# A change to a kernel

A Trainium2 kernel in raw Bass. Each change is traced through the code before it is run; then its result is given, and at the end why.

## The inputs

From the reference program:

~~~python
D_MODEL = 1024
BATCH = 1
SEQ = 2048
DEPTH = 1
DEC_BATCH = 8
DEC_SEQ = 8
PAST_LEN = 4096
PAGE_SIZE = 128
HEAD_DIM = 64
ATTN_WIDTH = D_MODEL // 2
N_HEADS = ATTN_WIDTH // HEAD_DIM
N_KV_HEADS = 2
Q_PER_KV = N_HEADS // N_KV_HEADS
KV_WIDTH = N_KV_HEADS * HEAD_DIM
N_IDX_HEADS = 4
IDX_DIM = 64
TOPK_MAX = 256
Q_BLOCK = 128
ROPE_THETA = 10000.0
SSM_WIDTH = D_MODEL - ATTN_WIDTH
SSM_GROUP = 16
N_SSM_GROUPS = SSM_WIDTH // SSM_GROUP
SSM_STATE = 64
DT_MIN = 1e-3
DT_MAX = 1e-1
D_FF = 4 * D_MODEL
RMS_EPS = 1e-6
NEG = -1e30
OFF_Q = 0
OFF_K = OFF_Q + ATTN_WIDTH
OFF_V = OFF_K + KV_WIDTH
OFF_QI = OFF_V + KV_WIDTH
OFF_KI = OFF_QI + N_IDX_HEADS * IDX_DIM
OFF_WI = OFF_KI + IDX_DIM
OFF_U = OFF_WI + N_IDX_HEADS
IN_WIDTH = OFF_U + SSM_WIDTH
kernel_name = 'hymba_dsa_s5_decoder_step'
~~~

The reference program's inputs, by name, type and shape:

~~~text
x_prompt: float32 [1, 2048, 1024]
x_sample: float32 [8, 8, 1024]
cache_k: float32 [1, 320, 128, 2, 64]
cache_v: float32 [1, 320, 128, 2, 64]
cache_kidx: float32 [1, 320, 128, 64]
state_ssm_re: float32 [1, 8, 32, 64]
state_ssm_im: float32 [1, 8, 32, 64]
page_table: int32 [8, 32]
norm_mix_pre: float32 [1, 1024]
w_in: float32 [1, 1024, 1604]
lambda_re: float32 [1, 32, 64]
lambda_im: float32 [1, 32, 64]
log_dt: float32 [1, 32]
b_re: float32 [1, 32, 64, 16]
b_im: float32 [1, 32, 64, 16]
c_re: float32 [1, 32, 16, 64]
c_im: float32 [1, 32, 16, 64]
d_skip: float32 [1, 512]
w_glu: float32 [1, 512, 512]
b_glu: float32 [1, 512]
w_out: float32 [1, 1024, 1024]
norm_mix_post: float32 [1, 1024]
norm_ffn_pre: float32 [1, 1024]
w_up: float32 [1, 1024, 4096]
w_down: float32 [1, 4096, 1024]
norm_ffn_post: float32 [1, 1024]
~~~

## The kernel

This version passes the check below. Parts that the changes do not touch are left out, as marked.

~~~python
from contextlib import ExitStack
import numpy as np
import concourse.bass as bass
from concourse import mybir
from concourse.alu_op_type import AluOpType as ALU
ACT = mybir.ActivationFunctionType
AX = mybir.AxisListType
F32 = mybir.dt.float32
F32R = mybir.dt.float32r
I32 = mybir.dt.int32
BF16 = mybir.dt.bfloat16
I8 = mybir.dt.int8
P = 128
D = 1024
KD = D // P
SEQ = 2048
NPT = SEQ // P
NT = NPT + 1
NTOK = NT * P
DECB, DECT = 8, 8
NS = DECB * DECT
# ... lines 22 to 31 left out
GP = G // 2
CH = 8
# ... lines 34 to 36 left out
DFF = 4096
# ... lines 38 to 41 left out
DT, MAG, TH, K1, K2, RS, RC, SIN, COS, AR, AI, DEN, CR, CI, X, Y_, W_, R8, PR, PI_, NAI = range(21)
# ... lines 43 to 53 left out
def project_inputs(nc, A, ident, out_ok, stored, par):
    with ExitStack() as ctx:
        sb = lambda n, s, d=F32: ctx.enter_context(nc.sbuf_tensor(n + "_sb1", s, d))
        sem = lambda n: ctx.enter_context(nc.semaphore(n))
        R = {n: sb(n, s) for n, s in (("kiT", [P, NTOK]), ("V", [P, NT, P]), ("wi", [P, NT, NIH]))}
# ... lines 59 to 101 left out
        with nc.Block() as block:
# ... lines 103 to 130 left out
            def _(sp):
# ... lines 132 to 166 left out
            def _(act):
# ... lines 168 to 222 left out
            def _(dve):
# ... lines 224 to 319 left out
            def _(pool):
# ... lines 321 to 340 left out
            def _(pe):
# ... lines 342 to 384 left out
        with nc.Block() as block:
            @block.gpsimd
            def _(pool):
# ... lines 388 to 390 left out
        self.eng, self.sem, self.n = eng, sem, 0
# ... lines 392 to 394 left out
    def wait(self):
        self.eng.wait_ge(self.sem, self.n)
# ... lines 397 to 408 left out
class Parameters:
    NAMES = ("lam_re", "lam_im", "log_dt", "b_re", "b_im", "c_re", "c_im", "d_skip")
    AT = (0, 5 * (NT - 4), 9 * (NT - 4), 9 * (NT - 4) + 28, 186, DECB * NPAGE)
    def __init__(self, nc, A, ctx, room):
        sb = lambda n, s, d=F32: room.enter_context(nc.sbuf_tensor(n + "_par", s, d))
        shapes = ([P, GP],) * 3 + ([P, GP, GC],) * 4 + ([GC, G],)
        self.A, self.tile = A, {n: sb(n, s) for n, s in zip(self.NAMES, shapes)}
# ... lines 416 to 422 left out
        A = self.A
# ... lines 424 to 431 left out
def state_space(nc, A, ident, fin_st, par):
    NSC = 2 * DECB
    CT, AT = (P, P, NSC), (0, P, 2 * P)
    NALL = 2 * P + NSC
    HG = GP // 2
    BT_END, W0_END, KT_END, Y = 32, 48, 56, 72
    with ExitStack() as ctx:
        sb = lambda n, s, d=F32: ctx.enter_context(nc.sbuf_tensor(n + "_sb2", s, d))
        sem = lambda n: ctx.enter_context(nc.semaphore(n))
        br, bi, cr, ci, dsk = (par.tile[n] for n in ("b_re", "b_im", "c_re", "c_im", "d_skip"))
        T = sb("T", [P, 2, GP, P])
# ... lines 443 to 450 left out
        MT = sb("MT", [P, G, CH * GC])
# ... lines 452 to 454 left out
        H = sb("H", [P, 2, GP, NALL])
# ... lines 456 to 458 left out
        U = [z.rearrange("p (j c) -> p j c", j=CH) for z in (flat(MT[:]), flat(H[:, 1])[:, 0:4096], mix[:, 4096:8192])]
# ... lines 460 to 477 left out
        with nc.Block() as block:
# ... lines 479 to 483 left out
            def _(sp):
# ... lines 485 to 509 left out
            def _(pool):
# ... lines 511 to 522 left out
            def _(act):
# ... lines 524 to 555 left out
            def _(dve):
# ... lines 557 to 599 left out
                for v in range(2):
                    gs = slice(HG * v, HG * v + HG)
                    dve.wait_ge(bank_free, Y if v else W0_END)
                    tr, ti = Tr[:, gs, :], Ti[:, gs, :]
# ... lines 604 to 652 left out
            def _(pe):
# ... lines 654 to 704 left out
        with nc.Block() as block:
            @block.gpsimd
            def _(pool):
                pool.sem_clear(range(min(s.num for s in spent), max(s.num for s in spent) + 1))
def blend(nc, A, ident, par):
    NG, NU, KQ = 4, DFF // P, 2
    ND = NU // KQ
    RING = 3
    nt = lambda g: 4 + (g == NG - 1)
# ... lines 714 to 726 left out
    ATTEND = tuple(tuple(range(4 * s, 4 * s + 4)) for s in range(4))
# ... lines 728 to 741 left out
    PPC, NC, NK, NPAIR = KC // PAGE, PAST // KC, PAST + DECT, DECB // 2
# ... lines 743 to 754 left out
    def feed_units(g):
        T = nt(g)
        out = [(("W", g, 0, i), 5.4) for i in range(T)]
        at = [(2 * i, ("W", g, 1, i), 0.0) for i in range(T)] + [(2 * i + 12, ("N", g, i), 0.0) for i in range(T)]
# ... lines 759 to 764 left out
        at = [(2 * q, ("D", g, ND - 1, q), 2.7) for q in range(T)]
# ... lines 766 to 789 left out
    for g in range(1, NG):
        assert place["A", g, n_bank(g) + 5] < place["D", g - 1, ND - 2, 0]
    feed = [u for u in plan if u[0] not in ("S", "A", "AB", *SAMPLE)]
    is_last = lambda u: u[2] == nt(u[1]) - 1 and u[3] == 0
    queued = [u for u in feed if u[0] not in "ME" or is_last(u)]
    before = {u: None for u in feed}
    before.update(zip(queued[1:], queued))
    splits_at = {u: [] for u in feed}
    feats_at = {u: [] for u in feed}
    for g in range(NG):
        if g == 0:
# ... lines 801 to 816 stand in the diff
        splits_at["U", g, 2].append(("u", g, 3))
        for m in range(ND - 2):
            splits_at["U", g, 2 * m + 2].append(("d", g, 2 * m))
            splits_at["U", g, 2 * m + 3] += [("d", g, 2 * m + 1), ("u", g, 2 * m + 4)]
            splits_at["D", g, m, 0].append(("u", g, 2 * m + 5))
        splits_at["U", g, NU - 2].append(("d", g, NU - 4))
        splits_at["U", g, NU - 1].append(("d", g, NU - 3))
        splits_at["D", g, ND - 2, 0].append(("d", g, NU - 2))
        splits_at["D", g, ND - 2, 1].append(("d", g, NU - 1))
# ... lines 826 to 832 stand in the diff
            out += [("d", g, 2 * m), ("d", g, 2 * m + 1), ("u", g, 2 * m + 4), ("u", g, 2 * m + 5)]
        return out + [("d", g, c) for c in range(NU - 4, NU)]
# ... lines 835 to 845 stand in the diff
        where = max((feed.index(at_split[o]) for o in old), default=0)
        if x == ("u", 0, 3):
            where = feed.index(("N", 0, nt(0) - 1))
# ... lines 849 to 862 stand in the diff
        if x[0] != "wo":
            kept_at[x] = ("UP" if x[0] == "u" or x[2] >= NU - 2 else "DN", x[2] % 2)
            n_kept[kept_at[x]] = kept_no[x] = n_kept.get(kept_at[x], 0) + 1
    ready_slot, ready_turn, ready_at, n_ready = {}, {}, {u: [] for u in feed}, [0] * WSLOTS
    used_at = lambda x: (("U", x[1], x[2] + (x[1] == NG - 1 and x[2] % 2 == 0)) if x[0] == "u" else ("D", x[1], x[2] // 2, nt(x[1]) - 1))
    for g in range(1, NG):
        for n, x in enumerate(stream(g)):
            z = ready_slot[x] = n % WSLOTS
            n_ready[z] += 1
            ready_turn[x] = n_ready[z]
# ... lines 873 to 879 stand in the diff
    bank_no, freed_by, n_free = {}, [], {"act": 0, "dve": 0}
    def fill(key, engine):
        bank_no[key] = len(freed_by)
        n_free[engine] += 1
        freed_by.append((engine, n_free[engine]))
    tiles_of = lambda g: range(nt(g))
# ... lines 886 to 888 left out
    both = lambda u: u[1] == NG - 1 and u[2] % 2
# ... lines 890 to 915 left out
    full_at = lambda key: bank_no[key] + 1
    nb = lambda u: 1 + both(u)
    all_up = lambda g, j: full_at(("U", g, j, int(both(("U", g, j)))))
    all_down = lambda g, m: full_at(("D", g, m, 1, nt(g) - 1))
    hid_done = lambda g, j: hid_no["U", g, j, int(both(("U", g, j)))]
    tile0 = lambda g: 4 * g
    last_tile = lambda g: tile0(g) + nt(g)
# ... lines 923 to 943 left out
    head_no, score_no, turn_no, prob_no, bank_of, n = {}, {}, {}, {}, {}, 0
# ... lines 945 to 955 left out
    tile_at = lambda s, j: next((t for t in ATTEND[s] if last_of(t) == j), None)
    for s in range(4):
        for j in range(n_bank(s) + 6):
            if (s, j) in bank_of:
                turn_no["p", *bank_of[s, j]] = m
                m += 1
            if tile_at(s, j - 4) is not None:
# ... lines 963 to 971 stand in the diff
        SIDE = 44 * KB + 256
        MAIN = 128 * KB
        KS = ctx.enter_context(nc.sbuf_tensor("KS_sb", [P, NKV, SEQ], F32R))
        R = {n: ctx.enter_context(nc.sbuf_tensor(n + "_sb", s, F32)) for n, s in (
            ("kT_s", [P, NS]), ("kiT", [P, NTOK]), ("V", [P, NPT, P]), ("wi", [P, NT, NIH]))}
# ... lines 977 to 979 left out
        at = [base]
        def place_at(n, s, d=F32, size=-1):
            t = nc.alloc_sbuf_tensor_at(n + "_b", s, d, offset=at[0])
# ... lines 983 to 990 stand in the diff
        raw = place_at("raw", [P, 4, D])
# ... lines 992 to 996 left out
        assert at[0] <= base + MAIN
        ssum, mean, root, rs = (place_at(n, [P, n_stat]) for n in ("ssum", "mean", "root", "rs"))
        newton = place_at("newton", [P, 8])
        side = at[0] + (-at[0] % 64)
        at[0] = side
# ... lines 1002 to 1008 left out
        end_s = at[0]
        at[0] = side
        qh, ql = (place_at(n, [P, NKV, QPK, P], F32R) for n in ("qh", "ql"))
        mk = place_at("mk", [P, 2, SEQ], BF16)
# ... lines 1013 to 1019 stand in the diff
        rinv = place_at("rinv", [P, NH])
        end_a = at[0]
        at[0] = side
        XS, HS = place_at("xs_both", [P, KD, P], F32R), place_at("hs", [P, 4, P], F32R)
        xs_part = lambda z: XS[:, :, NS * z:NS * z + NS]
        pairs, fold = place_at("pairs", [P, 2, P]), place_at("fold", [P, NS])
        FS = place_at("fs", [P, 2, KD, P], F32R)
        hrs = place_at("hrs", [P, 2, NS])
        accs = place_at("accs", [P, D])
        assert max(end_s, end_a, at[0]) <= base + SIDE + MAIN + 2048, (end_s - base, end_a - base, at[0] - base)
        SLOTS = 9
        assert base <= par.kic_at
        kic, at[0] = par.kic, par.kic_at + 3 * DECB * KC * 4
# ... lines 1033 to 1035 left out
        at[0] = base
        kv = place_at("kv", [P, SLOTS, 2, PPC, 2, P])
        after_kv, at[0] = at[0], base + 8 * KB
# ... lines 1039 to 1041 left out
        at[0] = after_kv
# ... lines 1043 to 1062 left out
        def dn(m, c):
            z = UP if m == ND - 1 else DN
            return z[:, c * D:(c + 1) * D], z[:, (2 + c) * D:(3 + c) * D]
        def piece(x):
            if x[1]:
                return ready[:, ready_slot[x], 0], ready[:, ready_slot[x], 1]
            return up(x[2]) if x[0] == "u" else dn(x[2] // 2, x[2] % 2)
        kept_src = lambda x: (UP if kept_at[x][0] == "UP" else DN)[:].rearrange("p (z c n) -> p z c n", z=2, c=2)[:, :, x[2] % 2]
        def hid(j, b):
            s = 2 * (j // 2 % 2) + j % 2
            if b:
# ... lines 1074 to 1084 stand in the diff
        f_in = xs[:].rearrange("p (s k q) -> p s k q", s=2, q=P)
# ... lines 1086 to 1099 stand in the diff
                    return full_at(("U", g, c - 1, "pair"))
                return all_up(g, c - 2) if c >= 2 else all_down(g - 1, ND - 1) if g else 0
            m = c // 2
            return full_at(("W", g, 1, nt(g) - 1)) if m == 0 else all_up(g, NU - 1) if m == ND - 1 else all_down(g, m - 1)
        sem = lambda n: ctx.enter_context(nc.semaphore(n + "_b"))
        pst = lambda n, s: ctx.enter_context(nc.psum_tensor(n, s, F32))
        ring = [pst(f"r{i}", [P, 512]) for i in range(RING)]
        sc = [pst(f"sc{i}", [P, 512]) for i in range(2)]
# ... lines 1108 to 1119 stand in the diff
        x_ld, gp_ld, gb_ld, x2_ld = [sem("x_ld0_"), sem("x_ld1_")], sem("gp_ld"), sem("gb_ld"), sem("x2_ld")
        x2_st, y_st = [sem(f"x2_st{i}_") for i in range(5)], [sem(f"y_st{i}_") for i in range(5)]
# ... lines 1122 to 1125 left out
        sc_full, sc_free, nmx_ok, prob_ok, tr_full, tr_free, pT_used, o_ok, mz_ok = (
            sem(x) for x in ("sc_full", "sc_free", "nmx_ok", "prob_ok", "tr_full", "tr_free", "pT_used", "o_ok", "mz_ok"))
        aT_st = [sem("aT_st0_"), sem("aT_st1_")]
        spt_ld, ss_ld, kic_ld, kv_ld = sem("spt_ld"), sem("ss_ld"), par.kic_ld, [[sem(f"kv_ld{i}_{b}_") for i in range(SLOTS)] for b in range(2)]
# ... lines 1130 to 1138 left out
        wait = lambda eng, s, v: eng.wait_ge(s, v) if v > 0 else None
# ... lines 1140 to 1149 left out
        def load_pages(eng, i, queue):
# ... lines 1151 to 1153 left out
            _, pages = nc.values_load_multi_w_load_instructions(spt[0:1, n:n + PPC], engines=(which,), min_val=0, max_val=A["kv_pages"].shape[0] - 1)
# ... lines 1155 to 1179 left out
        with nc.Block() as block:
            @block.sync
            def _(sp):
                def load_ready(x):
                    kind, g, c = x
                    n = stream(g).index(x)
                    if g == 1 and n == 0:
                        for z in n_kept:
                            sp.wait_ge(kept_st[z], 16 * n_kept[z])
                    if n < 2:
                        sp.wait_ge(ring_full, full_at(("W", g, 1, 1)))
# ... lines 1191 to 1197 stand in the diff
                        k, _, b = stream(g)[n - WSLOTS]
                        if k == "d":
                            sp.wait_ge(ring_full, all_down(g, b // 2))
                        elif g == NG - 1 and b % 2 == 0:
                            sp.wait_ge(ring_full, full_at(("U", g, b + 1, "pair")))
                        else:
                            sp.wait_ge(ring_full, all_up(g, b))
                    sp.dma_start(ready[:, ready_slot[x]].bitcast(F32), ws_d[kind][c]).then_inc(ready_ld[ready_slot[x]], 16)
# ... lines 1206 to 1237 stand in the diff
                def feed_part(u):
                    kind, g = u[0], u[1] if len(u) > 1 else 0
                    if kind == "B":
                        sp.wait_ge(aTs_st, 16)
# ... lines 1242 to 1248 stand in the diff
                    if kind == "B":
                        for i in range(2):
# ... lines 1251 to 1266 stand in the diff
                        sp.wait_ge(res_ok, t + 1)
                        sp.dma_start(x2_d[t], acc(u[2])).then_inc(x2_st[u[2]], 16)
                        if u[2] + 2 < nt(g):
                            load_x(g, u[2] + 2)
                    if kind == "U" and u[2] == 0:
                        sp.wait_ge(mixn_ok, last_tile(g))
                        sp.dma_start(gbuf[:], A["g_ffn"]).then_inc(gb_ld, 16)
                    if kind == "E" and is_last(u):
                        sp.wait_ge(ring_full, all_down(g, ND - 1))
                        if g == 0:
                            for z in range(2):
                                sp.wait_ge(kept_st["UP", z], 16 * n_kept["UP", z])
                        for i in tiles_of(g):
                            dst = UP[:, i * D:(i + 1) * D].bitcast(F32) if i < 4 else xs[:]
                            if i == 4:
                                sp.wait_ge(res_ok, last_tile(g))
                            sp.dma_start(dst, x2_d[tile0(g) + i]).then_inc(x2_ld, 16)
                    if kind == "E" and u[3] == 4:
# ... lines 1285 to 1287 left out
                        dst, src = (A["y_p"][t * P:(t + 1) * P, :], acc(i)) if t < NPT else (A["y_s"], acc(i)[0:NS, :])
                        sp.dma_start(dst, src).then_inc(y_st[i], 16)
# ... lines 1290 to 1306 left out
                def load_mask(t):
# ... lines 1308 to 1312 left out
                    sp.wait_ge(mask_st[n % 2], 16 * (n // 2 + 1))
# ... lines 1314 to 1321 stand in the diff
                        if s:
                            for i in range(2):
                                sp.wait_ge(aT_st[i], 16 * 2 * s)
# ... lines 1325 to 1372 left out
                for u in plan:
                    if u[0] in SAMPLE:
# ... lines 1375 to 1394 left out
                        if u == ("SO", NPAIR - 1, 2):
                            sp.wait_ge(aTs_ok, 4 * NPAIR)
                            sp.dma_start(A["a_d"][NPT], aTs[:]).then_inc(aTs_st, 16)
# ... lines 1398 to 1409 left out
                    elif u[0] == "Z":
                        for i in range(5):
                            sp.wait_ge(y_st[i], 16 * (NG if i < 4 else 1))
# ... lines 1413 to 1415 left out
            def _(pe):
                def bank(key):
# ... lines 1418 to 1420 left out
                        pe.wait_ge(free[engine], v)
# ... lines 1422 to 1435 stand in the diff
                        pe.wait_ge(ready_ld[ready_slot[x]], 16 * ready_turn[x])
                    else:
                        pe.wait_ge(lo_ok, split_no[x])
                    return piece(x)
                def turn_x(g, i):
                    pe.wait_ge(xn_ok, tile0(g) + i + 1)
                    for b in range(2):
                        x = bank(("N", g, i, b))
                        for a in range(4):
                            mm = pe.transpose(x[:, a * P:(a + 1) * P], acc(i)[:, (4 * b + a) * P:(4 * b + a + 1) * P], ident[:])
                        mm.then_inc(ring_full, 1)
                def go_up(g, j):
                    if j == 0:
                        pe.wait_ge(free_dve, freed_by[bank_no["N", g, nt(g) - 1, 1]][1])
                    hi, lo = weights(("u", g, j))
                    if both(("U", g, j)):
# ... lines 1452 to 1457 left out
                        mm.then_inc(ring_full, 1)
# ... lines 1459 to 1463 left out
                    mm.then_inc(ring_full, 1)
                    if both(("U", g, j)):
                        if j == 1:
                            pe.wait_ge(fold_ok, 1)
                        pe.wait_ge(free_dve, freed_by[bank_no["U", g, j, "pair"]][1])
# ... lines 1469 to 1477 left out
                def go_down(g, m, r):
                    parts = [weights(("d", g, 2 * m + c)) for c in range(KQ)]
                    pe.wait_ge(h_lo_ok, hid_done(g, 2 * m + 1))
                    for h, i in down_banks(g)[2 * r:2 * r + 2]:
                        x = bank(("D", g, m, h, i))
                        tok, col = slice(i * P, (i + 1) * P), slice(512 * h, 512 * h + 512)
                        for c in range(KQ):
                            hi, lo = parts[c]
# ... lines 1486 to 1493 left out
                        mm.then_inc(ring_full, 1)
# ... lines 1495 to 1517 left out
                    pe.matmul(sc[i % 2][:, 0:w], ql[:, kv, a, :], KS[:, kv, cols], start=False, stop=True).then_inc(sc_full, 1)
# ... lines 1519 to 1524 stand in the diff
                    pe.wait_ge(prob_ok, n + 1)
# ... lines 1526 to 1529 left out
                def values(t, h, b):
                    pe.wait_ge(tr_free, turn_no["p", t, h, b] + 1)
# ... lines 1532 to 1553 left out
                def sample_index(c):
                    rows = slice(HD * (c % 2), HD * (c % 2) + HD)
                    if c <= NC:
# ... lines 1557 to 1561 left out
                        for k in range(2):
                            for b in range(4 * k, 4 * k + 4):
                                src = kic[rows, (c // 2) % 3, b, :] if c < NC else R["kiT"][rows, SEQ + b * DECT:SEQ + (b + 1) * DECT]
# ... lines 1565 to 1658 left out
                for u in plan:
# ... lines 1660 to 1669 left out
                    elif u[0] == "N":
                        turn_x(*u[1:])
                    elif u[0] == "U":
# ... lines 1673 to 1678 left out
            def _(act):
                def split(x):
# ... lines 1681 to 1688 stand in the diff
                def feature(g, i):
                    wait(act, ring_full, all_down(g - 1, ND - 2 if i < 2 else ND - 1) if g else 0)
                    n = feat_no[g, i]
# ... lines 1692 to 1700 stand in the diff
                    act.activation(junk, acc(u[2]), ACT.Square, accum_out=ssum[:, col_of[x]:col_of[x] + 1]).then_inc(ss_ok, 1)
                def square_root(u):
# ... lines 1703 to 1706 left out
                def behind(u):
                    if u is None:
                        return
                    kind = u[0]
                    if kind == "W":
                        g, h, i = u[1:]
                        act.wait_ge(ring_full, full_at(u))
                        wait(act, y_st[i], 16 * g if i < 4 else 0)
# ... lines 1715 to 1720 stand in the diff
                            dst = X[0][:, 4 * b:4 * b + 4, i * P:(i + 1) * P] if i < 4 else xs_part(0)[:, 4 * b:4 * b + 4]
                            act.activation(dst, x[:, :, 0:P if i < 4 else NS], ACT.Copy).then_inc(x_hi_ok, 1)
                    elif kind == "U":
                        g, j = u[1:]
                        for b in range(nb(u)):
                            act.wait_ge(ring_full, full_at((*u, b)))
                            wait(act, h_lo_ok, hid_done(g, j - 2) if j >= 2 else hid_done(g - 1, NU - 1) if g else 0)
# ... lines 1728 to 1730 left out
                    elif kind == "D":
                        g, m, r = u[1:]
                        for h, i in down_banks(g)[2 * r:2 * r + 2]:
# ... lines 1734 to 1736 left out
                            act.wait_ge(ring_full, full_at(key))
# ... lines 1738 to 1742 left out
                            act.activation(dst, ring[bank_no[key] % RING][:], ACT.Copy).then_inc(free_act, 1)
                    elif kind == "F":
                        for h in range(2):
                            act.wait_ge(ring_full, full_at((*u, h)))
                            act.activation(acc(u[2])[0:NS, 512 * h:512 * h + 512], ring[bank_no[*u, h] % RING][0:NS, :],
                                           ACT.Copy).then_inc(free_act, 1)
# ... lines 1749 to 1758 left out
                def feed_part(u):
# ... lines 1760 to 1770 left out
                    elif kind == "M" and u[3] == 5:
                        act.wait_ge(res_ok, tile0(g) + u[2] + 1)
                        square_sum(u)
                    elif kind == "E" and u[3] == 0:
                        act.wait_ge(h_lo_ok, hid_done(g, NU - 1))
# ... lines 1776 to 1790 left out
                def select_part(s, p, k):
                    ts = SELECT[s]
                    if p < len(ts) and k % piece_step(p) == 0 and k // piece_step(p) < len(pieces(ts[p])):
# ... lines 1794 to 1797 left out
                        for b in range(2 * u, min(2 * u + 2, banks(t))):
                            i, w = index_bank[t, h, b], part_w(width(t), 512, b)
                            act.wait_ge(s_full, i + 1)
                            act.activation(relu[:, r % 2, 512 * (b - 2 * u):512 * (b - 2 * u) + w], sring[i % SRING][:, 0:w],
# ... lines 1802 to 1810 stand in the diff
                    m = min(4, t + 1 - 4 * b)
                    act.wait_ge(tr_full, i + 1)
                    act.activation(pT[:, j % 3, 0:m, :], tr[i % 2][:, 0:m * P].rearrange("p (k q) -> p k q", q=P),
                                   ACT.Copy).then_inc(tr_free, 1)
# ... lines 1815 to 1826 left out
                def sample_part(u):
                    if u[0] == "SQ":
                        act.wait_ge(sc_ready, 1)
                        act.activation(qiS[:].rearrange("p b h t -> p h b t"),
                                       ring[2][:, 0:NIH * NS].rearrange("p (h b t) -> p h b t", h=NIH, t=DECT), ACT.Copy).then_inc(qiS_ok, 1)
# ... lines 1832 to 1859 left out
                    elif u[0] == "SO" and u[2] == 2:
                        r = u[1]
                        act.wait_ge(st_full, (NC + 2) * (r + 1))
                        for par in range(2):
                            for b in range(2):
                                rows, tok = slice(HD * par, HD * par + HD), (2 * r + b) * DECT
                                src = ring[0][rows, b * 64:b * 64 + 64].rearrange("p (f a t) -> p f a t", a=2, t=DECT)[:, :, par, :]
# ... lines 1867 to 1894 left out
            def _(pool):
# ... lines 1896 to 1991 left out
            def _(dve):
                c = Count(dve, own)
                def split(x):
                    dve.wait_ge(hi_ok, split_no[x])
                    hi, lo = split_of(x)
                    dve.tensor_tensor(lo, raw_of(x), hi.bitcast(F32), ALU.subtract).then_inc(lo_ok, 1)
# ... lines 1998 to 2007 stand in the diff
                    if u[0] == "N":
                        g, i = u[1:]
                        for b in range(2):
                            dve.wait_ge(x_hi_ok, 2 * (tile0(g) + i) + b + 1)
                            x = ring[bank_no[*u, b] % RING][:].rearrange("p (a q) -> p a q", a=4)
                            hi, lo = [z[:, :, i * P:(i + 1) * P] for z in X] if i < 4 else [xs_part(z) for z in range(2)]
                            dve.tensor_tensor(lo[:, 4 * b:4 * b + 4], x[:, :, 0:P if i < 4 else NS], hi[:, 4 * b:4 * b + 4].bitcast(F32),
                                              ALU.subtract).then_inc(free_dve, 1)
                    elif u[0] == "D":
                        g, m, r = u[1:]
                        for h, i in down_banks(g)[2 * r:2 * r + 2]:
# ... lines 2019 to 2021 left out
                            dve.wait_ge(ring_full, full_at(key))
# ... lines 2023 to 2028 left out
                def copy_pair(u):
                    key = (*u, "pair")
                    dve.wait_ge(ring_full, full_at(key))
# ... lines 2032 to 2148 left out
                def output(t):
                    dve.wait_ge(prob_ok, head_no[t, NH - 1] + 1)
                    c.step(dve.reciprocal(rinv[:], rsum[:, t % 2, :]))
                    dve.wait_ge(pT_used, prob_no[t, NH - 1, banks(t) - 1] + 1)
# ... lines 2153 to 2158 stand in the diff
                        if t < 2:
                            dve.wait_ge(mz_ok, 3)
# ... lines 2161 to 2174 left out
                def attend_step(s, j):
                    if (s, j + ahead(s)) in bank_of:
# ... lines 2177 to 2182 stand in the diff
                    c.step(dve.tensor_tensor(x, x, partner, ALU.add))
                def sample_search(n):
# ... lines 2185 to 2188 left out
                    else:
                        b = BITS - n
                        dve.wait_ge(scount_ok, n)
                        c.step(dve.scalar_tensor_tensor(out=sboth[:, 0:1], in0=scount[:, 1:2], scalar=2.0, in1=scount[:, 0:1],
                                                        op0=ALU.mult, op1=ALU.subtract))
# ... lines 2194 to 2298 left out
def hybrid_layer(nc, A):
    A = dict(A)
    A["u_d"] = nc.dram_tensor("u_d", (NTOK, G * GC), F32).ap()
    for n in ("qh_d", "ql_d"):
        A[n] = nc.dram_tensor(n, (NT, P, 4, P), F32).ap()
    for n in ("kh_d", "kl_d"):
        A[n] = nc.dram_tensor(n, (P, NTOK), F32).ap()
# ... lines 2306 to 2309 left out
    A["a_d"] = nc.dram_tensor("a_d", (NT, P, 4, P), F32).ap()
    A["so_d"] = nc.dram_tensor("so_d", (NT, P, 4, P), F32).ap()
# ... lines 2312 to 2316 left out
    with ExitStack() as ctx:
        ident = ctx.enter_context(nc.sbuf_tensor("ident_sb", [P, P], F32))
        ident_ld, stored, fin_st, *out_ok = (ctx.enter_context(nc.semaphore(n)) for n in ("ident_ld", "stored", "fin_st", "out_ok0", "out_ok1"))
        with nc.Block() as block:
            @block.sync
            def _(sp):
# ... lines 2323 to 2390 left out
~~~

## The check

Each version is built for the chip and then run in the instruction-level simulator with its race detector on. The run must end, and the outputs must be finite and agree with the reference within bounds. A version can fail by a data race, a semaphore race, a deadlock, NaN or inf, wrong values, a read of memory that it has not written, or a refusal by the build. The simulator fills memory that was never written with NaN and refuses most reads of bytes that still belong to an earlier tile.

## Change 1, to the kernel above

~~~diff
--- before.py
+++ after.py
@@ -801,16 +801,13 @@
             splits_at["B",] += [("wo", 0, 0, k) for k in range(8)]
             feats_at["B",] += [(0, 0), (0, 1)]
         else:
-            at = [("D", g - 1, ND - 2, 2), ("D", g - 1, ND - 2, 3), ("D", g - 1, ND - 1, 0), ("D", g - 1, ND - 1, 1)]
-            for k in range(8):
-                splits_at[at[k // 2]].append(("wo", g, 0, k))
             feats_at["D", g - 1, ND - 1, 2].append((g, 0))
             feats_at["D", g - 1, ND - 1, 3].append((g, 1))
         for i in range(2, nt(g)):
             feats_at["W", g, 0, i - 2].append((g, i))
-        splits_at["W", g, 1, 0] += [("wo", g, 1, k) for k in range(8)]
         if g:
             continue
+        splits_at["W", g, 1, 0] += [("wo", g, 1, k) for k in range(8)]
         splits_at["W", g, 1, 1].append(("u", g, 0))
         splits_at["W", g, 1, 2].append(("u", g, 1))
         splits_at["U", g, 1].append(("u", g, 2))
@@ -826,7 +823,7 @@
     splits = [x for u in feed for x in splits_at[u]]
     split_no = {x: n + 1 for n, x in enumerate(splits)}
     feats = [x for u in feed for x in feats_at[u]]
-    feat_no = {x: 2 * n for n, x in enumerate(feats)}
+    feat_no = {x: n for n, x in enumerate(feats)}
     def stream(g):
         out = [("u", g, j) for j in range(4)]
         for m in range(ND - 2):
@@ -835,11 +832,11 @@
     slot_of, turn_of, behind_of, loads_at = {}, {}, {}, {u: [] for u in feed}
     at_split = {x: u for u in feed for x in splits_at[u]}
     holder = {}
-    for x in [("wo", g, h, k) for g in range(NG) for h in range(2) for k in range(8)]:
-        slot_of[x], turn_of[x] = x[3], 2 * x[1] + x[2] + 1
+    for x in [("wo", 0, h, k) for h in range(2) for k in range(8)]:
+        slot_of[x], turn_of[x] = x[3], x[2] + 1
     for n, x in enumerate(stream(0)):
-        slot_of[x], turn_of[x] = n % 4, n // 4 + 1
-    for x in [("wo", 0, h, k) for h in range(2) for k in range(8)] + stream(0) + [("wo", 1, 0, k) for k in range(8)]:
+        slot_of[x], turn_of[x] = n % 4, 2 + n // 4 + 1
+    for x in [("wo", 0, h, k) for h in range(2) for k in range(8)] + stream(0):
         mine = (x[3],) if x[0] == "wo" else (2 * slot_of[x], 2 * slot_of[x] + 1)
         old = [holder[s] for s in mine if s in holder]
         behind_of[x] = max((split_no[o] for o in old), default=0)
@@ -849,14 +846,6 @@
         loads_at[feed[where]].append(x)
         for s in mine:
             holder[s] = x
-    for g in range(1, NG):
-        for k in range(8):
-            if g > 1:
-                behind_of["wo", g, 0, k] = 0
-                loads_at["U", g - 1, NU - 1 if k < 4 else NU - 1].append(("wo", g, 0, k))
-        for k in range(8):
-            behind_of["wo", g, 1, k] = split_no["wo", g, 0, k]
-            loads_at[at_split["wo", g, 0, k]].append(("wo", g, 1, k))
     WSLOTS = 6
     kept_at, kept_no, n_kept = {}, {}, {}
     for x in splits:
@@ -873,7 +862,7 @@
             if n < 4:
                 where = ("W", g, 1, 2)
             elif n < WSLOTS:
-                where = ("W", g, 1, 3) if n == 4 else ("N", g, nt(g) - 1)
+                where = ("N", g, nt(g) - 1)
             else:
                 where = feed[feed.index(used_at(stream(g)[n - WSLOTS])) + 1]
             ready_at[where].append(x)
@@ -963,9 +952,12 @@
                 turn_no["o", tile_at(s, j - 4)] = m
                 m += 1
     head_at = {n: x for x, n in head_no.items()}
+    output_at = {turn_no["o", t]: t for t in range(NPT)}
     last_bank = lambda n: turn_no["p", *head_at[n], banks(head_at[n][0]) - 1]
     x2_d = nc.dram_tensor("x2_d", (NT, P, D), F32).ap()
     m_d = nc.dram_tensor("m_d", (NPT, P, SEQ), BF16).ap()
+    wo_d = nc.dram_tensor("wo_d", (2, P, 2, KD, 512), F32).ap()
+    a2_d = nc.dram_tensor("a2_d", (NPT, P, 2, 4, P), F32).ap()
     ws_d = {k: nc.dram_tensor("ws_" + k, (NU, P, 2, D), F32).ap() for k in "ud"}
     with ExitStack() as ctx:
         KB = 1024
@@ -983,8 +975,10 @@
             n = size if size >= 0 else int(np.prod(s[1:])) * (2 if d == BF16 else 4)
             at[0] += n + -n % 32
             return t
+        x_both = nc.alloc_sbuf_tensor_at("x_both_b", [P, 2, KD, 512], F32R, offset=at[0])
         X = [place_at(f"x_{n}", [P, KD, 512], F32R) for n in ("hi", "lo")]
         H = place_at("h", [P, 8 * 512], F32R)
+        KEPT = 3
         ready = nc.alloc_sbuf_tensor_at("ready_b", [P, WSLOTS, 2, D], F32R, offset=at[0])
         DN = place_at("dn", [P, 8 * 512], F32R)
         UP = place_at("up", [P, 4 * D], F32R)
@@ -1013,7 +1007,7 @@
         prob = place_at("prob", [P, 2, SEQ])
         pT = place_at("pT", [P, 3, 4, P])
         o = place_at("o", [P, NH, HD])
-        aT = place_at("aT", [P, 2, 4, P])
+        aT = place_at("aT", [P, 2, 4, P], F32R)
         mx = place_at("mx", [P, 2, 4])
         nmx = place_at("nmx", [P, 2])
         rsum = place_at("rsum", [P, 2, NH])
@@ -1074,11 +1068,14 @@
                 return HS[:, s - 1:s + 1, 0:NS], HS[:, s - 1:s + 1, NS:P]
             z = H[:].rearrange("p (a t) -> p a t", t=512)
             return z[:, s], z[:, 4 + s]
-        def feat(i):
-            if i == 4:
-                return FS[:, 0], FS[:, 1]
-            z = (DN if i < 2 else H)[:].rearrange("p (i x k q) -> p i x k q", i=2, x=2, q=P)
-            return z[:, i % 2, 0], z[:, i % 2, 1]
+        def feat_both(i):
+            return FS[:] if i == 4 else (DN if i < 2 else H)[:].rearrange("p (i x k q) -> p i x k q", i=2, x=2, q=P)[:, i % 2]
+        feat = lambda i: (feat_both(i)[:, 0], feat_both(i)[:, 1])
+        kept_out = ready[:, 4:6].rearrange("p s z n -> p (s z) n")[:, 0:KEPT].rearrange("p k (z n) -> p z k n", z=2)
+        def out_weights(g, h, k):
+            if g and h and k < KEPT:
+                return kept_out[:, 0, k], kept_out[:, 1, k]
+            return X[0][:, k], X[1][:, k]
         raw_of = lambda x: raw[:].rearrange("p a (b n) -> p (a b) n", b=2)[:, slot_of[x]] if x[0] == "wo" else raw[:, slot_of[x]]
         g_pre = raw[:, 3, :]
         x_in = lambda i: (xs[:] if i % 2 else part[:].rearrange("p a n -> p (a n)"))
@@ -1086,14 +1083,12 @@
         junk = hr[:].rearrange("p a n -> p (a n)")
         def split_of(x):
             if x[0] == "wo":
-                return X[0][:, x[3]], X[1][:, x[3]]
+                return out_weights(0, x[2], x[3])
             return piece(x)
         def split_after(x):
             kind, g = x[0], x[1]
             if kind == "wo":
-                if x[2]:
-                    return full_at(("W", g, 0, nt(g) - 1))
-                return all_up(g - 1, NU - 1) if g else 0
+                return full_at(("W", g, 0, nt(g) - 1)) if x[2] else 0
             c = x[2]
             if kind == "u":
                 if g == NG - 1 and c >= 2 and c % 2 == 0:
@@ -1108,12 +1103,13 @@
         tr = [pst(f"tr{i}", [P, 512]) for i in range(2)]
         po = pst("po", [P, NH, HD])
         sring = [*sc, *tr]
-        raw_ld, wo_ld = [sem(f"raw_ld{i}_") for i in range(4)], [sem(f"wo_ld{i}_") for i in range(8)]
+        raw_ld = [sem(f"raw_ld{i}_") for i in range(8)]
         ready_ld = [sem(f"ready_ld{i}_") for i in range(WSLOTS)]
         kept_st = {z: sem(f"kept_st_{z[0]}{z[1]}") for z in n_kept}
         hi_ok, lo_ok, ring_full, free_act, free_dve = (sem(x) for x in ("hi_ok", "lo_ok", "ring_full", "free_act", "free_dve"))
         free = {"act": free_act, "dve": free_dve}
         f_ld, f_hi, f_lo = [sem("f_ld0_"), sem("f_ld1_")], sem("f_hi"), sem("f_lo")
+        fa_ld, aT_lo_ok, wo_st = [sem("fa_ld0_"), sem("fa_ld1_")], sem("aT_lo_ok"), sem("wo_st")
         sq_ok, h_hi_ok, h_lo_ok, add_pool, fold_ok = (sem(x) for x in ("sq_ok", "h_hi_ok", "h_lo_ok", "add_pool", "fold_ok"))
         ss_ok, mean_ok, root_ok, rs_ok, newt = (sem(x) for x in ("ss_ok", "mean_ok", "root_ok", "rs_ok", "newt"))
         mixn_ok, res_ok, xn_ok, x_hi_ok, yn_ok, y_ok = (sem(x) for x in ("mixn_ok", "res_ok", "xn_ok", "x_hi_ok", "yn_ok", "y_ok"))
@@ -1191,7 +1187,7 @@
                     elif n < 4:
                         sp.wait_ge(y_ok, tile0(g))
                     elif n < WSLOTS:
-                        sp.wait_ge(lo_ok, split_no["wo", g, 1, 3 if n == 4 else 7])
+                        sp.wait_ge(ring_full, full_at(("W", g, 1, nt(g) - 1)))
                         if n == 5:
                             sp.wait_ge(xn_ok, last_tile(g))
                     else:
@@ -1206,32 +1202,59 @@
                 def keep(x):
                     sp.wait_ge(lo_ok, split_no[x])
                     sp.dma_start(ws_d[x[0]][x[2]], kept_src(x).bitcast(F32)).then_inc(kept_st[kept_at[x]], 16)
+                def keep_out(x):
+                    sp.wait_ge(lo_ok, split_no[x])
+                    sp.dma_start(wo_d[x[2], :, :, x[3]], x_both[:, :, x[3]].bitcast(F32)).then_inc(wo_st, 16)
+                def load_out(g, h):
+                    if h == 0:
+                        if g == 1:
+                            sp.wait_ge(wo_st, 16 * 16)
+                            sp.wait_ge(lo_ok, split_no["d", 0, NU - 1])
+                        sp.wait_ge(ring_full, all_up(g - 1, NU - 1))
+                        for n, k in enumerate((0, KD // 2)):
+                            sp.dma_start(x_both[:, :, k:k + KD // 2].bitcast(F32), wo_d[0, :, :, k:k + KD // 2]).then_inc(raw_ld[2 * n + 1], 16)
+                        for z in range(2):
+                            sp.dma_start(kept_out[:, z].bitcast(F32), wo_d[1, :, z, 0:KEPT]).then_inc(raw_ld[5], 16)
+                    else:
+                        sp.wait_ge(ring_full, full_at(("W", g, 0, nt(g) - 1)))
+                        sp.dma_start(x_both[:, :, KEPT:KD].bitcast(F32), wo_d[1, :, :, KEPT:KD]).then_inc(raw_ld[7], 16)
                 def load(x):
                     wait(sp, lo_ok, behind_of[x])
                     kind, g = x[0], x[1]
                     if kind == "wo":
-                        if g > 1 and x[2] == 0:
-                            sp.wait_ge(ring_full, all_up(g - 1, NU - 2 if x[3] < 4 else NU - 1))
                         src = A["w_out"][x[3], :, 512 * x[2]:512 * x[2] + 512]
-                        sp.dma_start(raw_of(x), src).then_inc(wo_ld[slot_of[x]], 16)
+                        sp.dma_start(raw_of(x), src).then_inc(raw_ld[slot_of[x]], 16)
                     else:
                         if x[2] == 3 and kind == "u":
                             sp.wait_ge(xn_ok, last_tile(g))
-                        sp.dma_start(raw_of(x), A["w_up" if kind == "u" else "w_down"][x[2]]).then_inc(raw_ld[slot_of[x]], 16)
+                        sp.dma_start(raw_of(x), A["w_up" if kind == "u" else "w_down"][x[2]]).then_inc(raw_ld[2 * slot_of[x]], 16)
                 def load_features(g, i):
-                    t = tile0(g) + i
-                    sp.wait_ge(aT_st[t % 2], 16 * (t // 2 + 1)) if t < NPT else sp.wait_ge(aT_st[1], 16 * (NPT // 2))
+                    t, n = tile0(g) + i, feat_no[g, i]
                     if i == 0:
                         wait(sp, res_ok, tile0(g))
-                    for k, name in enumerate(("a_d", "so_d")):
-                        wait(sp, f_lo, feat_no[g, i] + k - 1)
-                        sp.dma_start(f_in[:, k], A[name][t]).then_inc(f_ld[k], 16)
+                    wait(sp, f_lo, n - 1)
+                    sp.dma_start(f_in[:, n % 2], A["so_d"][t]).then_inc(f_ld[n % 2], 16)
+                    if i == 4:
+                        sp.wait_ge(f_lo, n)
+                        sp.dma_start(f_in[:, 1 - n % 2], A["a_d"][t]).then_inc(f_ld[1 - n % 2], 16)
+                def load_attended(g, i):
+                    t, n = tile0(g) + i, feat_no[g, i]
+                    if i == 4:
+                        return
+                    sp.wait_ge(aT_st[t % 2], 16 * (t // 2 + 1))
+                    if g == 1 and i < 2:
+                        for z in range(2):
+                            sp.wait_ge(kept_st["DN", z], 16 * n_kept["DN", z])
+                    if g:
+                        sp.wait_ge(ring_full, all_down(g - 1, ND - 2 if i < 2 else ND - 1))
+                    wait(sp, fa_ld[n % 2], 16 * (n // 2))
+                    sp.dma_start(feat_both(i)[:, :, 0:4].bitcast(F32), a2_d[t]).then_inc(fa_ld[n % 2], 16)
                 def load_x(g, i):
                     t = tile0(g) + i
                     if i == 0:
                         wait(sp, add_pool, adds_of[g - 1] if g else 0)
                     elif i == 1:
-                        sp.wait_ge(f_lo, 2 * last_tile(g))
+                        sp.wait_ge(f_lo, last_tile(g) + (g == NG - 1))
                     else:
                         sp.wait_ge(res_ok, t - 1)
                     sp.dma_start(x_in(i), A["x_all"][t * P:(t + 1) * P, :]).then_inc(x_ld[i % 2], 16)
@@ -1242,7 +1265,9 @@
                     for x in loads_at[u]:
                         load(x)
                     for x in splits_at[u]:
-                        if x[0] != "wo":
+                        if x[0] == "wo":
+                            keep_out(x)
+                        else:
                             keep(x)
                     for x in ready_at[u]:
                         load_ready(x)
@@ -1251,16 +1276,22 @@
                             sp.wait_ge(so_st[i], 64 * ((len(BLOCKS) + 1 - i) // 2))
                         load_features(0, 0)
                     for f, i in feats_at[u]:
+                        load_attended(f, i)
                         if i + 1 < nt(f):
                             load_features(f, i + 1)
                     if kind == "D" and (u[2], u[3]) == (ND - 2, 0) and g + 1 < NG:
                         load_features(g + 1, 0)
+                    if kind == "D" and (u[2], u[3]) == (ND - 2, 2) and g + 1 < NG:
+                        load_out(g + 1, 0)
                     if kind == "W" and u[2:] == (1, 0):
+                        if g:
+                            load_out(g, 1)
                         wait(sp, yn_ok, tile0(g))
                         sp.dma_start(gbuf[:], A["g_post"]).then_inc(gb_ld, 16)
                         load_x(g, 0)
                         load_x(g, 1)
-                        sp.wait_ge(lo_ok, split_no["wo", g, 1, 7])
+                        if g == 0:
+                            sp.wait_ge(lo_ok, split_no["wo", g, 1, 7])
                         sp.dma_start(g_pre, A["g_ffn_pre"]).then_inc(gp_ld, 16)
                     if kind == "M" and u[3] == 5:
                         t = tile0(g) + u[2]
@@ -1314,8 +1345,8 @@
                     sp.dma_start(mk[:, t % 2, 0:width(t)], m_d[t, :, 0:width(t)]).then_inc(m_ld[t % 2], 16)
                 first = SELECT[0][0]
                 def store_output(t):
-                    sp.wait_ge(tr_free, turn_no["o", t] + 1)
-                    sp.dma_start(A["a_d"][t], aT[:, t % 2]).then_inc(aT_st[t % 2], 16)
+                    sp.wait_ge(aT_lo_ok, t + 1)
+                    sp.dma_start(a2_d[t], aT[:].bitcast(F32)).then_inc(aT_st[t % 2], 16)
                 def select_part(s, p, k):
                     ts = SELECT[s]
                     if p == 0 and k == 0:
@@ -1422,14 +1453,22 @@
                     return ring[n % RING]
                 def project_out(g, h, i):
                     if h == 0:
-                        pe.wait_ge(f_lo, feat_no[g, i] + 2)
+                        m = feat_no[g, i]
+                        pe.wait_ge(f_lo, m + 1 + (i == 4))
+                        if i < 4:
+                            pe.wait_ge(fa_ld[m % 2], 16 * (m // 2 + 1))
                     fh, fl = feat(i)
                     x = bank(("W", g, h, i))
                     for k in range(KD):
-                        if i == 0:
+                        if i == 0 and g == 0:
                             pe.wait_ge(lo_ok, split_no["wo", g, h, k])
-                        for n, (f, w) in enumerate(((fh, X[0]), (fh, X[1]), (fl, X[0]))):
-                            mm = pe.matmul(x[:], f[:, k], w[:, k], start=k == n == 0, stop=(k, n) == (KD - 1, 2))
+                        elif i == 0 and h == 0 and k % 4 == 0:
+                            pe.wait_ge(raw_ld[2 * (k // 4) + 1], 32 + 16 * g)
+                        elif i == 0 and h and k in (0, KEPT):
+                            pe.wait_ge(raw_ld[7 if k else 5], 32 + (16 if k else 32) * g)
+                        hi, lo = out_weights(g, h, k)
+                        for n, (f, w) in enumerate(((fh, hi), (fh, lo), (fl, hi))):
+                            mm = pe.matmul(x[:], f[:, k], w, start=k == n == 0, stop=(k, n) == (KD - 1, 2))
                     mm.then_inc(ring_full, 1)
                 def weights(x):
                     if x[1]:
@@ -1519,6 +1558,8 @@
                 def turn_bank(key):
                     n = turn_no[key]
                     wait(pe, tr_free, n - 1)
+                    if n - 2 in output_at:
+                        pe.wait_ge(aT_lo_ok, output_at[n - 2] + 1)
                     return tr[n % 2]
                 def turn_prob(t, h, b):
                     n = head_no[t, h]
@@ -1681,8 +1722,10 @@
                     s = slot_of[x]
                     if x[0] != "wo":
                         wait(act, kept_st[kept_at[x]], 16 * (kept_no[x] - 1))
-                    act.wait_ge((wo_ld if x[0] == "wo" else raw_ld)[s], 16 * turn_of[x])
+                    act.wait_ge(raw_ld[s if x[0] == "wo" else 2 * s], 16 * turn_of[x])
                     wait(act, ring_full, split_after(x))
+                    if x[0] == "wo" and x[2] and x[3] == 0:
+                        act.wait_ge(wo_st, 16 * 8)
                     if x[0] == "u" and x[2] < 2 and x[1]:
                         act.wait_ge(y_ok, tile0(x[1]))
                     act.activation(split_of(x)[0], raw_of(x), ACT.Copy).then_inc(hi_ok, 1)
@@ -1692,9 +1735,11 @@
                     if g == 1 and i < 2:
                         for z in range(2):
                             act.wait_ge(kept_st["DN", z], 16 * n_kept["DN", z])
-                    for k in range(2):
-                        act.wait_ge(f_ld[k], 16 * (n // 2 + 1))
-                        act.activation(feat(i)[0][:, 4 * k:4 * k + 4], f_in[:, k], ACT.Copy).then_inc(f_hi, 1)
+                    act.wait_ge(f_ld[n % 2], 16 * (n // 2 + 1))
+                    act.activation(feat(i)[0][:, 4:8], f_in[:, n % 2], ACT.Copy).then_inc(f_hi, 1)
+                    if i == 4:
+                        act.wait_ge(f_ld[1 - n % 2], 16 * ((n + 1) // 2 + 1))
+                        act.activation(feat(i)[0][:, 0:4], f_in[:, 1 - n % 2], ACT.Copy).then_inc(f_hi, 1)
                 def square_sum(u):
                     x = norm_of(u)
                     wait(act, ss_ok, sq_no[x] - 1)
@@ -1715,6 +1760,8 @@
                         act.activation(acc(i)[:, 512 * h:512 * h + 512], ring[bank_no[u] % RING][:], ACT.Copy).then_inc(free_act, 1)
                     elif kind == "N":
                         g, i = u[1:]
+                        if g == i == 0:
+                            act.wait_ge(wo_st, 16 * 16)
                         for b in range(2):
                             act.wait_ge(ring_full, full_at((*u, b)))
                             x = ring[bank_no[*u, b] % RING][:].rearrange("p (a q) -> p a q", a=4)
@@ -1802,9 +1849,10 @@
                                            ACT.Relu).then_inc(s_free, 1)
                 def keep_output(t):
                     n = turn_no["o", t]
-                    wait(act, aT_st[t % 2], 16 * (t // 2))
+                    if t:
+                        act.wait_ge(aT_st[(t - 1) % 2], 16 * ((t - 1) // 2 + 1))
                     act.wait_ge(tr_full, n + 1)
-                    act.activation(aT[:, t % 2], tr[n % 2][:].rearrange("p (f q) -> p f q", q=P), ACT.Copy).then_inc(tr_free, 1)
+                    act.activation(aT[:, 0], tr[n % 2][:].rearrange("p (f q) -> p f q", q=P), ACT.Copy).then_inc(tr_free, 1)
                 def keep_prob(t, h, b):
                     i, j = turn_no["p", t, h, b], prob_no[t, h, b]
                     wait(act, pT_used, j - 2)
@@ -1998,10 +2046,11 @@
                 def feature(g, i):
                     n = feat_no[g, i]
                     hi, lo = feat(i)
-                    for k in range(2):
-                        dve.wait_ge(f_hi, n + k + 1)
-                        dve.tensor_tensor(lo[:, 4 * k:4 * k + 4], f_in[:, k], hi[:, 4 * k:4 * k + 4].bitcast(F32),
-                                          ALU.subtract).then_inc(f_lo, 1)
+                    dve.wait_ge(f_hi, n + 1)
+                    dve.tensor_tensor(lo[:, 4:8], f_in[:, n % 2], hi[:, 4:8].bitcast(F32), ALU.subtract).then_inc(f_lo, 1)
+                    if i == 4:
+                        dve.wait_ge(f_hi, n + 2)
+                        dve.tensor_tensor(lo[:, 0:4], f_in[:, 1 - n % 2], hi[:, 0:4].bitcast(F32), ALU.subtract).then_inc(f_lo, 1)
                 def behind(u):
                     if u is None:
                         return
@@ -2153,6 +2202,11 @@
                     if t:
                         dve.wait_ge(tr_full, turn_no["o", t - 1] + 1)
                     dve.tensor_tensor(o[:], po[:], rinv[:, :, None].to_broadcast([P, NH, HD]), ALU.mult).then_inc(o_ok, 1)
+                def low_output(t):
+                    n = turn_no["o", t]
+                    dve.wait_ge(tr_free, n + 1)
+                    dve.tensor_tensor(aT[:, 1], tr[n % 2][:].rearrange("p (f q) -> p f q", q=P), aT[:, 0].bitcast(F32),
+                                      ALU.subtract).then_inc(aT_lo_ok, 1)
                 def mask_scores(t, h, b):
                     n, i, w = head_no[t, h], score_no[t, h, b], part_w(width(t), 512, b)
                     if h == b == 0:
@@ -2177,6 +2231,8 @@
                         mask_scores(*bank_of[s, j + ahead(s)])
                     if tile_at(s, j - 2) is not None:
                         output(tile_at(s, j - 2))
+                    if tile_at(s, j - 5) is not None:
+                        low_output(tile_at(s, j - 5))
                 other_half = [*range(16, 32), *range(16)]
                 def whole(x, partner):
                     c.step(dve.stream_shuffle(partner, x, other_half))
~~~

### Trace

1. Hunks in order.
 - Tables: `wo` splits remain for g=0 only. `feat_no` counts one per feature. `stream(0)` turns start two later. The g>=1 `wo` loads go. Ready loads n=4,5 move to `("N", g, nt(g)-1)`.
 - Memory: `output_at`, `wo_d`, `a2_d`, the alias `x_both` over X hi/lo, `KEPT = 3`, `aT` as F32R hi/lo, `feat_both`, `kept_out`, `out_weights`.
 - Semaphores: `raw_ld` becomes eight, `wo_ld` goes, `fa_ld`, `aT_lo_ok`, `wo_st` arrive.
 - SP: `keep_out`, `load_out`, `load_features`, `load_attended`, changed waits for `load_x`, `g_pre` and `store_output`.
 - PE: waits in `project_out` and `turn_bank`.
 - ACT: split, feature, N and `keep_output` waits.
 - DVE: one-half feature, new `low_output`.

2. Does sharing `raw_ld` break counts? `wo` 0,h,k raises `raw_ld[k]` to 16, then 32. u/d use `raw_ld[2*slot]` with turn `2 + n//4 + 1`: n=0 waits for 48, n=4 for 64, n=63 (slot 3, semaphore 6) for 288. Each load first waits for the split of the raw bytes' old holder, so no two turns overlap. Odd semaphores stay at 32. `load_out(g, 0)` adds 16 to 1 and 3, and 32 to 5; `load_out(g, 1)` adds 16 to 7. PE asks for 48/64/80 on 1 and 3, 64/96/128 on 5, and 48/64/80 on 7 for g=1..3. Every wait needs its whole set of DMAs.

3. Where does `kept_out` lie? `ready` starts at DN: 6*2*1024 = 12288 elements. DN takes 4096, UP 4096 and raw 4096, so slots 4 and 5 are raw. Three pieces of 1024 are raw[:,0:3]; `g_pre` is raw[:,3], disjoint. Each piece divides into z=2 by 512, matching `wo_d[1, :, z, 0:KEPT]`, [P,3,512].

4. Are those bytes free at D(g-1, ND-2, 2)? For g=1, SP waits for `split_no["d", 0, NU - 1]`, the last split reading raw. For g=2, `stream(1)` has 4+14*4+4 = 64 entries; n=58,59 are u30,u31 in slots 4,5, while n=60..63 are d28..d31 in slots 0..3. `all_up(g - 1, NU - 1)` therefore releases slots 4,5 and also X. The same holds for g=3.

5. Could ready loads overwrite kept weights? n=4,5 wait on `full_at(("W", g, 1, nt(g) - 1))`, the last reader. n=5 also waits `xn_ok` for `g_pre`. The `g_pre` load for g>=1 loses its `lo_ok` wait, but SP already passed `load_out(g, 0)`, whose waits cover the old raw[:,3] data.

6. X contents. At g=0, `keep_out` reads `x_both[:, :, k]` after lo_ok. The h=1 split overwrites X: ACT waits `wo_st` 128 before k=0, and the h=1 stores cannot contribute because they need later splits. DVE's lo write follows hi_ok. Then N(0,0) overwrites X after `wo_st` 256. SP waits 256 before reading `wo_d`. All three hazards close. X hi is 16384 bytes, a multiple of 32, so the alias is contiguous.

7. h=1 for g>=1: DMA to X[3:8] follows the last W g 0 bank, and k<3 comes from raw. PE waits at k=0 and k=3 for i=0; later tiles follow in PE order. N writes X only after PE's transposes, which come after W g 1.

8. Can SP now stop early? At W(g,1,0) it waits for W g 0's last bank before `load_x`. The old code waited in the same unit for `wo` g,1,7, whose ACT split itself waited for that bank, and for `yn_ok`. Neither bank nor feature needs the `gbuf` or `load_x` that follows. For g=0 `keep_out` stands before `load_x` too, and the split does not use x.

9. Features. `load_features` n=0 and n=1 pass freely; n=2 waits f_lo 1, n=15 waits 14: feature n-2 is done and its half of `f_in` is free. Tile 16 (g=3, i=4): so_d goes into half 0, f_ld[0] reaches 144, and the wait is 16*9. Then f_lo 16 frees half 1; a_d is its ninth load after features 1,3..15, and the wait is 16*(17//2+1) = 144. f_hi and f_lo reach 17 and 18; PE waits 16+1+1. `load_x(3,1)` waits 17+1. For g=0 it waits 4. All agree. `a_d[NPT]` was stored before B's `aTs_st` wait.

10. `load_attended`: n=t for i<4; fa_ld[n%2] is issued singly, with the earlier increment awaited. n=0 gives 16, n=15 gives 128, equal to PE's waits. The destination [P,2,4,P] matches `a2_d[t]`, and ACT/DVE write only 4:8. DN is free after D ND-2 (d28,d29 in slots 0,1), plus kept_st for g=1; H is free after D ND-1. Needed progress comes from PE, ACT, DVE and Pool with weights already loaded, so SP's block ends. For g=0 SP sits behind `aTs_st`, which comes after the sample readers of that memory.

11. `aT` is one hi/lo pair. keep_output(0) is free; keep_output(1) waits aT_st[0] 16; keep_output(15) waits aT_st[0] 128, store 14. `low_output` waits tr_free n+1, so ACT has read the bank and written hi. It has one PSUM input and one SBUF input, legal for VectorE, into SBUF. The store waits aT_lo_ok t+1.

12. Does PE overwrite `tr` while DVE reads? `turn_bank` for n waits tr_free n-1 and, if n-2 is an output, `aT_lo_ok`. That is a bank conflict the Trainium skill's PSUM page says raises an error if left unguarded; here it is guarded. `sring` also contains `tr`. At the next selection SP waits aT_st 16*2*s, after the stores and hence after DVE. The PE line that follows those loads is left out.

13. Deadlock around turns: o is turned at last+4, turn n+2 comes at last+6 at the earliest, and DVE's low step is last+5. With range n_bank+6 the last low step, n_bank+4, exists. The ACT step calling `keep_output` and the SP step calling `store_output` are left out; a later ACT step could wait on DVE. The printed code shows no such cycle, though this remains open.

14. Semaphores: 8+4 before, 8+2+1+1 after, so no growth. The `aT` byte size is unchanged.

15. No fault was found. The riskiest new access is `low_output` reading `tr` after ACT; `pe.wait_ge(aT_lo_ok, output_at[n - 2] + 1)` closes it. The remaining doubt is the unseen step positions. The forecast is a pass.

Verdict before the run: it passes the check (chance of passing: 80 in 100).

### Result

The version read memory that it had not written, or went out of bounds.

~~~text
RuntimeError: Attempt to read data for sbuf tensor x_both_b_8601 (id: 67) accessed memory that's potentially conflicting with
  - x_hi_b_8602 (line 974, 
~~~

## Trying a fix

The message names a read through `x_both_b_8601` of bytes conflicting with `x_hi_b_8602`; its list is cut after line 974, the allocation inside `place_at`. Change 1 adds `x_both` over the two `X` tensors. At g=0, `split_of` takes `X[0][:, k], X[1][:, k]` from `out_weights`, so ACT and DVE write the halves as x_hi and x_lo. `keep_out` then reads them as `x_both[:, :, x[3]]`. The semaphores order this, but the bytes still belong to the other tensors. Step 6 checked only timing and contiguity. The reverse slip follows at g>=1: `load_out` writes `x_both`, while PE reads `X`. A repair must give each weight one name from write to read. Both directions meet in the return of `out_weights`. Changing it leaves the transposed activations, always written and read as `X`, untouched. `kept_out` already stays within `ready`.

~~~diff
--- before.py
+++ after.py
@@ -1076,5 +1076,5 @@
             if g and h and k < KEPT:
                 return kept_out[:, 0, k], kept_out[:, 1, k]
-            return X[0][:, k], X[1][:, k]
+            return x_both[:, 0, k], x_both[:, 1, k]
         raw_of = lambda x: raw[:].rearrange("p a (b n) -> p (a b) n", b=2)[:, slot_of[x]] if x[0] == "wo" else raw[:, slot_of[x]]
         g_pre = raw[:, 3, :]
~~~

Splits, stores, reloads and output matmuls now all name the output weights outside `kept_out` through `x_both`, while unit N rewrites every byte as `X` before the up projections read it. Addresses, shapes, counts and total space stay the same. The existing `ready` over `raw` arrangement supports changing names by a fresh write. The main risk is a second fault previously hidden: the left-out step order around `low_output`, or one of the new waits. A pass is more likely than not. Chance of passing: 77 in 100.

The patched version passed the check.

The pass confirms that naming the output weights through `x_both` cures the fault for the check, and no second fault appeared behind it; the patched version was not run on a chip. The patch only quiets the check: addresses, waits and data movement are unchanged, so no overlap and no part of the change is given up. Allocating `x_both` alone and taking `X` as its two halves would be another place to mend.

## Why change 1 failed

The rule is the check's own: most reads of bytes that still belong to another tensor are refused, however well semaphores order them. Before the change, splits wrote the output weights through `X` and the PE read them through `X`, and no DMA stored or reloaded those bytes under another name. The fault lies in the declared ownership, and the patch moves no data. Chip behaviour was not run.

On a chip. Only the checker objects to this; by the code and the pages no harm to the result on a chip follows (not run).

The trace in hindsight. Step 6 stopped short. The ordering and the address layout that it gives hold, but it took equal addresses and a semaphore as enough and did not ask under which name `keep_out` reads what the splits wrote through `X`. Step 7 left the reverse direction unexamined: it placed the h=1 load in X[3:8] without asking under which name the DMA writes and the PE reads. Step 15 therefore named `low_output` as the riskiest new access and forecast a pass wrongly.

The older overlay `ready` differs: `load_ready` writes it and `piece` reads it under that same name for g>=1, while `kept_src` reads `UP` and `DN` under the names used by the split. Step 3's byte map for `kept_out` holds.

The semaphore and feature counts recomputed from steps 2, 9 and 14 also hold. Step 1 has a small slip with no bearing on the result: only the ready load n=4 moves to `("N", g, nt(g) - 1)`, since the removed line already placed n=5 there.

To carry over. When a change lays a second named allocation over existing SBUF tensors, list the writer and reader of each byte by allocation name as well as by address and semaphore; this checker accepts a read under the name that last wrote the bytes and refuses most reads under the other name.
